# A change to a kernel

A Trainium2 kernel in raw Bass. Each change is traced through the code before it is run; then its result is given, and at the end why.

## The inputs

From the reference program:

~~~python
D_MODEL = 1024
BATCH = 1
SEQ = 128
DEPTH = 2
DEC_BATCH = 1
DEC_SEQ = 1024
PAST_LEN = 128
GRID_W = 64
N_EVEN = (DEPTH + 1) // 2
N_ODD = DEPTH // 2
EPS = 1e-6
NEG = -1e30
CONV_W = 4
D_RNN = D_MODEL // 2
RG_BLOCKS = 8
RG_BLOCK = D_RNN // RG_BLOCKS
RG_C = 8.0
N_HEADS = 8
N_KV = 2
HEAD_DIM = 64
Q_GROUP = N_HEADS // N_KV
WINDOW = 128
ATT_BLOCK = 128
ROPE_AXIS = HEAD_DIM // 2
ROPE_BASE = 10000.0
EVEN_SPLIT = [D_RNN, 2 * D_RNN, 2 * D_RNN + N_HEADS * HEAD_DIM, 2 * D_RNN + (N_HEADS + N_KV) * HEAD_DIM]
EVEN_IN = 2 * D_RNN + (N_HEADS + 2 * N_KV) * HEAD_DIM
EVEN_OUT = D_RNN + N_HEADS * HEAD_DIM
DN_HEADS = 8
DN_DK = 128
DN_DV = 128
DN_CHUNK = 64
DN_HK = DN_HEADS * DN_DK
DN_HV = DN_HEADS * DN_DV
DN_QKV = 2 * DN_HK + DN_HV
ODD_IN = DN_QKV + DN_HV + 4 * DN_HEADS
D_FF = -(-8 * D_MODEL // (3 * 256)) * 256
kernel_name = "hybrid_flow_prefix_rglru_swa_gdn_step"
~~~

The reference program's inputs, by name, type and shape:

~~~text
x_prompt: float32 [1, 128, 1024]
x_sample: float32 [1, 1024, 1024]
c: float32 [1, 1024]
cache_attn_k: float32 [1, 1, 128, 2, 64]
cache_attn_v: float32 [1, 1, 128, 2, 64]
state_rglru: float32 [1, 1, 2, 512]
state_delta: float32 [1, 1, 2, 8, 128, 128]
c_ctx: float32 [1024]
w_mod: float32 [2, 1024, 6144]
b_mod: float32 [2, 6144]
g_mix: float32 [2, 1024]
g_ffn: float32 [2, 1024]
g_final: float32 [1024]
w_in_even: float32 [1, 1024, 1792]
conv_rg: float32 [1, 4, 512]
conv_rg_b: float32 [1, 512]
rg_wa: float32 [1, 2, 8, 64, 64]
rg_ba: float32 [1, 2, 512]
rg_wx: float32 [1, 2, 8, 64, 64]
rg_bx: float32 [1, 2, 512]
rg_lam: float32 [1, 2, 512]
attn_sink: float32 [1, 8]
w_out_even: float32 [1, 1024, 1024]
w_in_odd: float32 [1, 1024, 4128]
conv_dn: float32 [1, 4, 3072]
dn_a_log: float32 [1, 2, 8]
dn_dt_bias: float32 [1, 2, 8]
dn_o_norm: float32 [1, 128]
w_out_odd: float32 [1, 1024, 1024]
w_gu: float32 [2, 1024, 5632]
w_down: float32 [2, 2816, 1024]
~~~

## The kernel

This version passes the check below. Parts that the changes do not touch are left out, as marked.

~~~python
from contextlib import ExitStack
import numpy as np
import concourse.bass as bass
from concourse import mybir
F32 = mybir.dt.float32
F32R = mybir.dt.float32r
BF16 = mybir.dt.bfloat16
ACT = mybir.ActivationFunctionType
ALU = mybir.AluOpType
AX = mybir.AxisListType
ds = bass.ds
P = 128
D = 1024
KC = D // P
TP = 128
TL = 1024
T = TP + TL
NT = T // P
TW = 384
TT = T // TW
EPS = 1e-6
NEG = -1e30
# ... lines 23 to 30 left out
FF_G = FF_CH // 2
# ... lines 32 to 34 left out
FFN_PANELS = 6 * FF_G
STREAM = EVEN_PANELS + OUT_PANELS + FFN_PANELS + 1 + ODD_PANELS + OUT_PANELS + FFN_PANELS
PAD = 2
SH1, SC1, GA1, SH2, SC2, GA2 = range(6)
def three_products(pe, out, wh, wl, xh, xl, first, last):
    pe.matmul(out, wh, xh, start=first, stop=False)
    pe.matmul(out, wh, xl, start=False, stop=False)
    return pe.matmul(out, wl, xh, start=False, stop=last)
class Count:
    def __init__(self, nc, ctx, name):
        self.sem = ctx.enter_context(nc.semaphore(name))
        self.base = 0
    def wait(self, eng, n):
        eng.wait_ge(self.sem, n + self.base)
class Trunk:
    def __init__(self, nc, ctx, I, O):
# ... lines 51 to 56 left out
        self.psum = ctx.enter_context(nc.psum_tensor("psum", [P, 8, 512], F32))
        self.mod = sb("mod", [P, 96, 2])
        self.gain = sb("gain", [P, 5, KC])
        self.ones = sb("ones", [P, P])
        self.ident = sb("ident", [P, P])
        self.onep = sb("one_plus_scale", [P, KC, 2])
# ... lines 63 to 65 left out
        self.wh = [sb(f"panel_high{i}", [P, 1024], F32R) for i in range(2)]
        self.wl = [sb(f"panel_low{i}", [P, 1024], F32R) for i in range(2)]
        self.h_at = self.top
        self.hh = sb("h_high", [P, KC, T], F32R)
        self.hl = sb("h_low", [P, KC, T], F32R)
        self.x_at = self.top
        self.x = sb("x", [P, KC, T])
        self.rest = self.top
        self.hi_chunk = self.h_at
        self.lo_chunk = self.h_at + 4 * KC * T
        def count(name):
            return Count(nc, ctx, name)
        self.raw_full = [count(f"raw_full{i}") for i in range(2)]
        self.split_high = count("split_high")
        self.split_low = count("split_low")
        self.panel_used = count("panel_used")
        self.p0 = 0
        self.modvec_ready = count("modvec_ready")
        self.squared = count("squared")
        self.mean_ready = count("mean_ready")
        self.std_ready = count("std_ready")
        self.rstd_ready = count("rstd_ready")
        self.normed, self.normed_pool = count("normed"), count("normed_pool")
        self.high_ready = count("high_ready")
        self.low_ready = count("low_ready")
        self.low_pool = count("low_pool")
        self.shifted, self.high_pool = count("shifted"), count("high_pool")
        self.set_free = count("set_free")
        self.gate_ready = count("gate_ready")
        self.prod_ready = count("prod_ready")
        self.mid_high = count("mid_high")
        self.mid_low = count("mid_low")
        self.added = count("added")
        self.down_full = count("down_full")
        self.mod_full = [count(f"mod_full{i}") for i in range(2)]
        self.mod_step = count("mod_step")
        self.rows_full, self.rows_ready = count("cond_rows_full"), count("cond_rows_ready")
    def at(self, name, shape, dt, offset):
        return self.nc.alloc_sbuf_tensor_at(name, shape, dt, offset=offset)
    @staticmethod
    def size(shape, dt=F32):
        n = 2 if dt == BF16 else 4
        for x in shape[1:]:
            n *= x
        return n
    def placer(self, stage, offset, end):
        where = [offset]
        def sb(name, shape, dt=F32):
            t = self.at(f"{stage}_{name}", shape, dt, where[0])
            where[0] = (where[0] + self.size(shape, dt) + 31) // 32 * 32
            assert where[0] <= end, (stage, name, where[0] - end)
            return t
        return sb
    def sp_load(self, sp, p, buf):
        sp.wait_ge(self.split_low.sem, p - 1)
        src = self.I["stream"][p] if isinstance(p, int) else self.I["stream"][ds(p, 1)].rearrange("a p n -> p (a n)")
        sp.dma_start(self.raw[buf][:], src).then_inc(self.raw_full[buf].sem, 16)
    def sp_stream(self, sp, n):
        p0 = self.p0
        with sp.Fori(0, n // 2) as g:
            for i in range(2):
                self.sp_load(sp, 2 * g + (p0 + 2 + i), (p0 + i) % 2)
        if n % 2:
            self.sp_load(sp, p0 + n + 1, (p0 + n + 1) % 2)
    def act_split(self, act, p, buf):
        act.wait_ge(self.raw_full[buf].sem, (p + (2 - buf)) * 8)
        if not (isinstance(p, int) and p < 2):
            act.wait_ge(self.panel_used.sem, p - 1)
        act.activation(self.wh[buf][:], self.raw[buf][:], ACT.Copy).then_inc(self.split_high.sem, 1)
    def pool_split(self, pool, p, buf):
# ... lines 136 to 143 stand in the diff
        if n % 2:
            self.pool_split(pool, p0 + n, (p0 + n) % 2)
def segments(t):
    return [(0, TP, 0), (TP, TW - TP, 1)] if t == 0 else [(0, TW, 1)]
FIRST_MOD = 8
MOD_LAYER = 24
class Mod:
    def __init__(self, s, name, offset, pairs=2):
        self.rows = s.at(f"{name}_cond_rows", [P, 2, D], F32, offset)
        self.panels = [s.at(f"{name}_mod_panels{i}", [P, 2, D], F32, offset + 8192 * (i + 1))
                       for i in range(pairs)]
def sp_mod(s, sp, m, g, par):
    if not (isinstance(g, int) and g < FIRST_MOD + 2):
        sp.wait_ge(s.mod_step.sem, 5 * g - 6)
    sp.dma_start(m.panels[par][:], s.I["wmod"][ds(2 * g, 2)].rearrange("a p n -> p a n")
                 ).then_inc(s.mod_full[par].sem, 16)
def dve_mod(s, dve, panels, rows, g):
    for a in range(2):
        for m in range(2):
            n = 2 * a + m
            if n or not isinstance(g, int) or g > 0:
                dve.wait_ge(s.mod_step.sem, 5 * g + n)
            s.nc.vector.tensor_tensor_reduce(
                out=s.psum[:, 6:8, :], in0=panels[:, a, :].rearrange("p (b w) -> p b w", b=2),
                in1=rows[:, m, :].rearrange("p (b w) -> p b w", b=2), scale=1.0, scalar=0.0,
                op0=ALU.mult, op1=ALU.add, accum_out=s.acc[:, a, m:m + 1]).then_inc(s.mod_step.sem, 1)
    dve.wait_ge(s.mod_step.sem, 5 * g + 4)
    to = s.mod[:, ds(2 * g, 2), :]
    dve.tensor_tensor(to, to, s.acc[:], ALU.add).then_inc(s.mod_step.sem, 1)
def dve_mod_ring(s, dve, m, g, par):
    dve.wait_ge(s.mod_full[par].sem, 8 * g - (48 + 8 * par))
    dve_mod(s, dve, m.panels[par], m.rows, g)
class Squares:
    STEPS = 2 * (KC - 1)
    BANKS = (6, 7, 5)
    def __init__(self, s):
        self.s = s
        self.acc, self.sq = (s.at(part, [P, T], F32, s.rest + (8 + i) * 4 * T)
                             for i, part in enumerate(("square_sum", "square")))
    def dve(self, dve, f):
        s, x = self.s, self.s.x[:, f, :]
        if f >= 2:
            s.squared.wait(dve, 2 * f - 1)
        dve.tensor_tensor((self.sq if f else self.acc)[:], x, x, ALU.mult).then_inc(s.squared.sem, 1)
        if 0 < f < KC - 1:
            s.squared.wait(dve, 2 * f)
            dve.tensor_tensor(self.acc[:], self.acc[:], self.sq[:], ALU.add).then_inc(s.squared.sem, 1)
    def pe(self, pe):
        s = self.s
        s.squared.wait(pe, 0)
        for t in range(TT):
            cols = slice(t * TW, (t + 1) * TW)
            pe.matmul(s.psum[:, self.BANKS[t], 0:TW], s.ones[:], self.acc[:, cols], start=True, stop=False)
            pe.matmul(s.psum[:, self.BANKS[t], 0:TW], s.ones[:], self.sq[:, cols], start=False, stop=True
                      ).then_inc(s.mean_ready.sem, 1)
    def done(self):
        self.s.squared.base += self.STEPS
class Norm:
    POOL = (5, 6, 7)
    def __init__(self, s, ctx, layer, which, load=False, squares=None):
        self.s, self.layer, self.which, self.load = s, layer, which, load
        shift, scale = (SH1, SC1) if which == 0 else (SH2, SC2)
        self.squares = squares
        self.sh = (layer * 6 + shift) * 8
        self.sc = (layer * 6 + scale) * 8
        sb = s.placer(f"norm{layer}{which}", s.rest, s.rest + 46080)
        if load:
            self.sq = [sb(f"square{i}", [P, KC, TW]) for i in range(2)]
        self.std = [sb(f"std{i}", [P, TW]) for i in range(TT)]
        self.rstd = [sb(f"rstd{i}", [P, TW]) for i in range(TT)]
        self.xn = sb("x_scaled", [P, KC, TW])
        if load:
            def sem(name):
                return ctx.enter_context(s.nc.semaphore(name))
            self.small = sem("constants_full")
            self.x_full = [sem(f"x_full{t}") for t in range(TT)]
            self.pair_full = [sem(f"first_mod{i}") for i in range(5)]
            self.m = Mod(s, "first", s.h_at, FIRST_MOD)
# ... lines 222 to 224 left out
    def wait_tile(self, eng, t):
        s = self.s
        s.low_ready.wait(eng, (t + 1) * (KC - len(self.POOL)))
        s.low_pool.wait(eng, (t + 1) * len(self.POOL))
    def wait_chunk(self, eng, t, c):
        s, mine = self.s, self.dves()
        if c in self.POOL:
            s.low_pool.wait(eng, t * len(self.POOL) + self.POOL.index(c) + 1)
        else:
            s.low_ready.wait(eng, t * len(mine) + mine.index(c) + 1)
    def sp(self, sp):
        s, I = self.s, self.s.I
        if self.load:
# ... lines 238 to 242 left out
            for g in range(FIRST_MOD):
                sp.dma_start(m.panels[g][:], I["wmod"][2 * g:2 * g + 2].rearrange("a p n -> p a n")
                             ).then_inc(self.pair_full[self.load_of(g)], 16)
                if 2 <= g < 2 + TT:
                    cols = slice((g - 2) * TW, (g - 1) * TW)
                    sp.dma_start(x[:, :, cols], I["x"][:, :, cols]).then_inc(self.x_full[g - 2], 16)
# ... lines 249 to 252 left out
    def act(self, act):
        s, x, psum, load = self.s, self.s.x, self.s.psum, self.load
# ... lines 255 to 277 left out
        if load:
            act.wait_ge(s.raw_full[0].sem, 16)
            act.activation(s.wh[0][:], s.raw[0][:], ACT.Copy).then_inc(s.split_high.sem, 1)
        mine, pools = self.dves(), len(self.POOL)
        def high(t, n):
            c = mine[n]
            s.normed.wait(act, t * len(mine) + n + 1)
            for o, w, i in segments(t):
                a = act.activation(s.hh[:, c, t * TW + o:t * TW + o + w], self.xn[:, c, o:o + w],
# ... lines 287 to 298 left out
        def high_pool(t, n):
            s.shifted.wait(act, t * pools + n + 1)
            act.activation(s.hh[:, self.POOL[n], t * TW:(t + 1) * TW], self.xn[:, self.POOL[n], :], ACT.Copy
                           ).then_inc(s.high_pool.sem, 1)
        for t in range(TT):
# ... lines 304 to 307 left out
    def pe(self, pe):
# ... lines 309 to 312 left out
        for t in range(TT):
            if t >= 2:
                s.std_ready.wait(pe, t - 1)
            for c in range(KC):
                if c % 4 == 0:
                    s.squared.wait(pe, 2 * t + 1 + c // 4)
                mm = pe.matmul(s.psum[:, self.bank(t), 0:TW], s.ones[:], self.sq[t % 2][:, c, :],
                               start=c == 0, stop=c == KC - 1)
            mm.then_inc(s.mean_ready.sem, 1)
    def dves(self):
        return [c for c in range(KC) if c not in self.POOL]
    def pool(self, pool):
        s, pools = self.s, len(self.POOL)
        if self.load:
            s.pool_split(pool, 0, 0)
        for t in range(TT):
            cols = slice(t * TW, (t + 1) * TW)
            s.rstd_ready.wait(pool, t + 1)
            for i, c in enumerate(self.POOL):
                if t:
                    s.low_pool.wait(pool, (t - 1) * pools + i + 1)
                pool.tensor_tensor(self.xn[:, c, :], s.x[:, c, cols], self.rstd[t][:], ALU.mult
                                   ).then_inc(s.normed_pool.sem, 1)
            for i, c in enumerate(self.POOL):
                s.high_pool.wait(pool, t * pools + i + 1)
                pool.tensor_tensor(s.hl[:, c, cols], self.xn[:, c, :], s.hh[:, c, cols].bitcast(F32),
                                   ALU.subtract).then_inc(s.low_pool.sem, 1)
    def dve(self, dve):
        s, x = self.s, self.s.x
        def reciprocal(t):
            s.std_ready.wait(dve, t + 1)
            dve.reciprocal(self.rstd[t][:], self.std[t][:]).then_inc(s.rstd_ready.sem, 1)
        if self.load:
            dve.sem_inc(s.set_free.sem, 2)
            dve.sem_inc(s.added.sem, 2)
            dve.wait_ge(self.small, 16 * 5)
            dve.wait_ge(s.rows_ready.sem, 1)
            for g in range(FIRST_MOD):
                dve.wait_ge(self.pair_full[self.load_of(g)], 16 if g < 2 else 32)
                dve_mod(s, dve, self.m.panels[g], self.m.rows, g)
                for t in {3: (0, 1), FIRST_MOD - 2: (2,)}.get(g, ()):
                    reciprocal(t)
            dve.wait_ge(s.mod_step.sem, 5 * FIRST_MOD)
        for i in range(2):
            v = dve.scalar_tensor_tensor(s.onep[:, :, i], s.mod[:, self.sc:self.sc + KC, i], 1.0,
                                         s.gain[:, 2 * self.layer + self.which, :], ALU.add, ALU.mult)
        v.then_inc(s.modvec_ready.sem, 1)
        s.modvec_ready.wait(dve, 1)
        mine = self.dves()
        for t in range(TT):
            if not self.load:
                reciprocal(t)
            s.rstd_ready.wait(dve, t + 1)
            for n, c in enumerate(mine):
                if t >= 1:
                    s.low_ready.wait(dve, (t - 1) * len(mine) + n + 1)
                for o, w, i in segments(t):
                    v = dve.scalar_tensor_tensor(self.xn[:, c, o:o + w], x[:, c, t * TW + o:t * TW + o + w],
                                                 s.onep[:, c, i:i + 1], self.rstd[t][:, o:o + w],
                                                 ALU.mult, ALU.mult)
                v.then_inc(s.normed.sem, 1)
            for n, c in enumerate(mine):
                s.high_ready.wait(dve, t * len(mine) + n + 1)
                for o, w, i in segments(t):
                    cols = slice(t * TW + o, t * TW + o + w)
                    v = dve.scalar_tensor_tensor(s.hl[:, c, cols], self.xn[:, c, o:o + w],
                                                 s.mod[:, self.sh + c, i:i + 1],
                                                 s.hh[:, c, cols].bitcast(F32), ALU.add, ALU.subtract)
                v.then_inc(s.low_ready.sem, 1)
    def done(self):
        s = self.s
        s.modvec_ready.base += 1
        s.std_ready.base += TT
        s.rstd_ready.base += TT
        s.mean_ready.base += TT
        if self.load:
            s.squared.base += 2 * TT
        for c in (s.normed_pool, s.shifted, s.high_pool, s.low_pool):
            c.base += TT * len(self.POOL)
        for c in (s.normed, s.high_ready, s.low_ready):
            c.base += TT * (KC - len(self.POOL))
def pe_chunk(s, pe, buf, k):
    w = slice(k * P, (k + 1) * P)
    for t in range(TT):
        cols = slice(t * TW, (t + 1) * TW)
        mm = three_products(pe, s.psum[:, t, 0:TW], s.wh[buf][:, w], s.wl[buf][:, w], s.hh[:, k, cols],
                            s.hl[:, k, cols], k == 0, k == KC - 1)
    return mm
def pe_panel(s, pe, p, buf, group, norm=None):
    pe.wait_ge(s.split_low.sem, p + 1)
    for t in range(TT):
        for k in range(KC):
            if norm is not None:
                norm.wait_chunk(pe, t, k)
            mm = three_products(pe, s.psum[:, 3 * group + t, 0:TW], s.wh[buf][:, k * P:(k + 1) * P],
# ... lines 408 to 413 stand in the diff
    return ap.rearrange("p (t w) -> p t w", w=TW)
def row(ap, c):
    return ap[:, c, :] if isinstance(c, int) else ap[:, ds(c, 1), :].rearrange("p a t -> p (a t)")
def in_proj_stage(s, out, n, norm):
    p0 = s.p0
    m = s.mods = Mod(s, "in", s.x_at)
    with s.nc.Block() as block:
        @block.sync
        def _(sp):
            norm.sp(sp)
            norm.wait_tile(sp, TT - 1)
            sp.dma_start(m.rows[:], s.I["cond"]).then_inc(s.rows_full.sem, 16)
            for i in range(2):
                sp_mod(s, sp, m, FIRST_MOD + i, i)
            def body(g):
                for i in range(2):
                    s.sp_load(sp, 2 * g + (p0 + 2 + i), (p0 + i) % 2)
                    sp_mod(s, sp, m, 2 * g + (FIRST_MOD + 2 + i), i)
            with sp.Fori(0, n // 2) as g:
                body(g)
        @block.gpsimd
        def _(pool):
            norm.pool(pool)
            s.pool_stream(pool, n)
        @block.scalar
        def _(act):
            norm.act(act)
            def body(g, rows=False):
                for i in range(2):
                    s.act_split(act, 2 * g + (p0 + i + 1), (p0 + i + 1) % 2)
                    if rows and i == 0:
                        act.wait_ge(s.rows_full.sem, 32)
                        act.activation(m.rows[:], m.rows[:], ACT.Silu).then_inc(s.rows_ready.sem, 1)
                    act.wait_ge(s.panel_used.sem, 2 * g + (p0 + i + 1))
                    act.activation(tiled(row(out, 2 * g + i)), banks(s, i), ACT.Copy
                                   ).then_inc(s.set_free.sem, 1)
            body(0, rows=True)
            with act.Fori(1, n // 2) as g:
                body(g)
        @block.tensor
        def _(pe):
            norm.pe(pe)
            def body(g, norm=None):
                for i in range(2):
                    s.set_free.wait(pe, 2 * g + (i + 1))
                    pe_panel(s, pe, 2 * g + (p0 + i), (p0 + i) % 2, i, norm if i == 0 else None)
            body(0, norm)
            with pe.Fori(1, n // 2) as g:
                body(g)
        @block.vector
        def _(dve):
            norm.dve(dve)
            dve.wait_ge(s.rows_ready.sem, 2)
            with dve.Fori(0, n // 2) as g:
                for i in range(2):
                    dve_mod_ring(s, dve, m, 2 * g + (FIRST_MOD + i), i)
            for i in range(2):
                dve_mod_ring(s, dve, m, n + FIRST_MOD + i, i)
    norm.done()
    s.p0 += n
    s.set_free.base += n
def add_gated(s, dve, f, group, gate):
    xf = row(s.x, f)
    g = [s.mod[:, ds(gate + f, 1), m:m + 1].rearrange("p a b -> p (a b)") for m in range(2)]
    b0 = 3 * group
# ... lines 479 to 482 left out
def out_proj_stage(s, layer, squares, y_last=None, back=None):
    p0, n = s.p0, OUT_PANELS
    reload = layer == 1
    with ExitStack() as ctx:
        if reload:
            x_in = ctx.enter_context(s.nc.semaphore("x_in"))
        block = ctx.enter_context(s.nc.Block())
        @block.sync
        def _(sp):
            if reload:
                sp.dma_start(s.x[:], s.x_dram).then_inc(x_in, 16)
            s.sp_stream(sp, n)
        @block.gpsimd
        def _(pool):
            s.pool_stream(pool, n)
        @block.scalar
        def _(act):
            if reload:
                act.activation(s.hh[:, KC - 1, :], y_last, ACT.Copy).then_inc(back.high, 1)
            with act.Fori(0, n // 2) as g:
                for i in range(2):
                    s.act_split(act, 2 * g + (p0 + i + 1), (p0 + i + 1) % 2)
        @block.tensor
        def _(pe):
            for f in range(n):
                s.set_free.wait(pe, f + 1)
                if reload and f == 0:
                    pe.wait_ge(back.low, KC)
                    pe_chunk(s, pe, p0 % 2, KC - 1).then_inc(s.panel_used.sem, 1)
                else:
                    pe_panel(s, pe, p0 + f, (p0 + f) % 2, f % 2)
        @block.vector
        def _(dve):
            if reload:
                dve.wait_ge(back.high, KC)
                dve.tensor_tensor(s.hl[:, KC - 1, :], y_last, s.hh[:, KC - 1, :].bitcast(F32), ALU.subtract
                                  ).then_inc(back.low, 1)
                dve.wait_ge(x_in, 16)
            for f in range(n):
                dve.wait_ge(s.panel_used.sem, p0 + f + 1)
                add_gated(s, dve, f, f % 2, (layer * 6 + GA1) * 8).then_inc(s.set_free.sem, 1)
                s.set_free.wait(dve, f + 3)
                squares.dve(dve, f)
    squares.done()
    s.p0 += n
    s.set_free.base += n
def ffn_stage(s, layer, norm, squares):
    p0 = s.p0
    gate_vec = (layer * 6 + GA2) * 8
    sb = s.placer(f"ffn{layer}", s.rest, s.rest + 74592)
    mid_h = [sb(f"mid_high{i}", [P, T], F32R) for i in range(4)]
    mid_l = [sb(f"mid_low{i}", [P, T], F32R) for i in range(4)]
    silu = sb("silu_gate", [P, T])
    prod = sb("product", [P, T])
    added, used = s.added, s.panel_used
    has_mod = layer == 0
    if has_mod:
        mods = Mod(s, "ffn", s.rest + 10 * 4 * T)
    MOD0 = MOD_LAYER
    with s.nc.Block() as block:
        def start(j):
            return 6 * j + (p0 - 2)
        @block.sync
        def _(sp):
            norm.sp(sp)
            if has_mod:
                sp.dma_start(mods.rows[:], s.I["cond"]).then_inc(s.rows_full.sem, 16)
                for i in range(2):
                    sp_mod(s, sp, mods, MOD0 + i, i)
            with sp.Fori(0, FFN_PANELS // 6) as g:
                if has_mod:
                    for k in range(2):
                        sp_mod(s, sp, mods, 2 * g + (MOD0 + 2 + k), k)
                for i in range(6):
# ... lines 557 to 572 stand in the diff
                act.activation(tiled(silu[:]), banks(s, 0), ACT.Silu).then_inc(s.gate_ready.sem, 1)
                s.act_split(act, g_panel + 2, buf)
                s.prod_ready.wait(act, c + 1)
                act.activation(mid_h[slot][:], prod[:], ACT.Copy).then_inc(s.mid_high.sem, 1)
            def pair(j, q, par):
                buf = p0 % 2
                hidden(2 * j, 2 * par, q, buf)
                hidden(2 * j + 1, 2 * par + 1, q + 2, buf)
            pair(0, p0, 0)
            with act.Fori(0, (FF_G - 1) // 2) as g:
                for i in range(2):
                    q = 12 * g + (start(1) + 6 * i)
                    pair(2 * g + (1 + i), q, 1 - i)
                    s.act_split(act, q + 5, (p0 + 1) % 2)
                    s.act_split(act, q + 6, p0 % 2)
            for p in range(p0 + FFN_PANELS - 1, p0 + FFN_PANELS + 1):
                s.act_split(act, p, p % 2)
# ... lines 590 to 603 stand in the diff
            def down(j, p, par, last=False):
                for f in range(KC):
                    buf = (p0 + f // 4) % 2
                    if f % 4 == 0:
                        pe.wait_ge(s.split_low.sem, p + (1 + f // 4))
                    if f == 0:
                        s.mid_low.wait(pe, 2 * j + 2)
                    if f < 2 and not last:
                        (s.gate_ready if f == 0 else s.prod_ready).wait(pe, 2 * j + 4)
                    else:
                        added.wait(pe, 8 * j + (f + 1))
                    for t in range(TT):
                        for i in range(2):
                            w = slice((4 * i + f % 4) * P, (4 * i + f % 4 + 1) * P)
                            cols = slice(t * TW, (t + 1) * TW)
                            mm = three_products(pe, s.psum[:, 3 * (f % 2) + t, 0:TW], s.wh[buf][:, w],
                                                s.wl[buf][:, w], mid_h[2 * par + i][:, cols],
                                                mid_l[2 * par + i][:, cols], i == 0, i == 1)
                    if f % 4 == 3:
# ... lines 623 to 629 stand in the diff
                    j, q = 2 * g + (1 + i), 12 * g + (start(1) + 6 * i)
                    for k in range(2):
                        gate_up(2 * j + k, q + 2 * k, 8 * j - 7 if k == 0 else None)
                    down(2 * g + i, q + 4, i)
            last = FF_G - 1
            down(last, p0 + FFN_PANELS - 2, last % 2, True)
        @block.vector
        def _(dve):
            def product(c, u_used):
                s.gate_ready.wait(dve, c + 1)
                dve.wait_ge(used.sem, u_used)
                if not (isinstance(c, int) and c == 0):
                    s.mid_high.wait(dve, c)
                    s.mid_low.wait(dve, c)
                dve.tensor_tensor(tiled(prod[:]), tiled(silu[:]), banks(s, 1), ALU.mult
                                  ).then_inc(s.prod_ready.sem, 1)
            def low(c, slot):
                s.mid_high.wait(dve, c + 1)
                dve.tensor_tensor(mid_l[slot][:], prod[:], mid_h[slot][:].bitcast(F32), ALU.subtract
                                  ).then_inc(s.mid_low.sem, 1)
            def add(j, f, d_used):
                if f % 4 == 3:
                    dve.wait_ge(used.sem, d_used + f // 4)
                else:
                    s.down_full.wait(dve, 6 * j + (f + 1 - f // 4))
                added.wait(dve, 8 * j + (f + 1))
                add_gated(s, dve, f, f % 2, gate_vec).then_inc(added.sem, 1)
# ... lines 657 to 672 stand in the diff
                    for k in range(2):
                        product(2 * j + k, q + (2 + 2 * k))
                        if k == 0:
                            low(2 * j, 2 * (1 - i))
                            if has_mod:
                                for k_ in range(2):
                                    dve_mod_ring(s, dve, mods, 4 * g + (MOD0 + 4 + 2 * i + k_), k_)
                    for f in range(KC):
                        add(2 * g + i, f, q + 5)
                        if f == 1:
                            low(2 * j + 1, 2 * (1 - i) + 1)
            last = FF_G - 1
            for f in range(KC):
                add(last, f, p0 + FFN_PANELS - 1)
                added.wait(dve, 8 * last + f + 3)
                squares.dve(dve, f)
    norm.done()
    squares.done()
    s.p0 += FFN_PANELS
    for c, n in ((s.gate_ready, FF_CH), (s.prod_ready, FF_CH), (s.mid_high, FF_CH), (s.mid_low, FF_CH),
                 (s.down_full, 6 * FF_G), (s.added, 8 * FF_G)):
        c.base += n
def final_stage(s, squares):
    nc, x, psum = s.nc, s.x, s.psum
    sb = s.placer("final", s.rest, s.rest + 64512)
    std = [sb(f"std{i}", [P, TW]) for i in range(2)]
    rstd = [sb(f"rstd{i}", [P, TW]) for i in range(2)]
    with nc.semaphore("y_stored") as y_stored, nc.Block() as block:
        @block.scalar
        def _(act):
            for t in range(TT):
                s.mean_ready.wait(act, t + 1)
                if t >= 2:
                    s.rstd_ready.wait(act, t - 1)
                act.activation(std[t % 2][:], psum[:, Squares.BANKS[t], 0:TW], ACT.Sqrt, bias=s.eps[:, 0:1]
                               ).then_inc(s.std_ready.sem, 1)
        @block.tensor
        def _(pe):
            squares.pe(pe)
        @block.vector
        def _(dve):
            for t in range(TT):
                s.std_ready.wait(dve, t + 1)
                dve.reciprocal(rstd[t % 2][:], std[t % 2][:]).then_inc(s.rstd_ready.sem, 1)
                s.rstd_ready.wait(dve, t + 1)
                for c in range(KC):
                    xt = x[:, c, t * TW:(t + 1) * TW]
                    v = dve.scalar_tensor_tensor(xt, xt, s.gain[:, 4, c:c + 1], rstd[t % 2][:],
                                                 ALU.mult, ALU.mult)
                v.then_inc(s.normed.sem, 1)
        @block.sync
        def _(sp):
            for t in range(TT):
                s.normed.wait(sp, t + 1)
                sp.dma_start(s.O["y"][:, :, t * TW:(t + 1) * TW], x[:, :, t * TW:(t + 1) * TW]
                             ).then_inc(y_stored, 16)
            sp.wait_ge(y_stored, 16 * TT)
            for i in range(2):
                n = (STREAM + PAD + 1 - i) // 2
                sp.wait_ge(s.raw_full[i].sem, 16 * n)
def even_buffer(s):
    return s.at("even", [P, EVEN_PANELS, T], F32, s.rest)
def rg_stage(s, even):
    nc, psum, I = s.nc, s.psum, s.I
# ... lines 737 to 753 left out
    with ExitStack() as ctx:
        def sem(name):
            return ctx.enter_context(nc.semaphore("rg_" + name))
# ... lines 757 to 782 left out
        def _(pe):
# ... lines 784 to 792 left out
            for g in range(RG_CH // 2):
                for i in range(2):
# ... lines 795 to 797 left out
                    for j in range(4):
                        pe.wait_ge(gate_read, 4 * c + (j + 1))
                        for t in range(TT):
# ... lines 801 to 809 left out
        def _(act):
# ... lines 811 to 819 left out
            def front(c, i):
                if not (isinstance(c, int) and c < 2):
# ... lines 822 to 837 left out
                for d in range(2):
                    act.wait_ge(a_ready, 2 * c + (d + 1))
                    if not (isinstance(c, int) and c == 0):
# ... lines 841 to 846 left out
            def high(c, i):
                act.wait_ge(y_step, 2 * c + 2)
                act.activation(row(s.hh, c), xc[i][:], ACT.Copy).then_inc(y_high, 1)
# ... lines 850 to 876 left out
        def _(dve):
# ... lines 878 to 895 left out
            def convolution(c, i):
                xr = row(even, c)
                if not (isinstance(c, int) and c < 2):
# ... lines 899 to 914 left out
            def scans(c, i):
                for d in range(2):
# ... lines 917 to 921 left out
                    for m, (lo, hi) in enumerate(((0, TP), (TP, T))):
                        cols = slice(lo, hi) if d == 0 else slice(hi - 1, lo - 1 if lo else None, -1)
                        v = dve.tensor_tensor_scan(h[:, cols], a[:, cols], b[:, cols],
# ... lines 925 to 934 left out
            def turn(c):
                x = even[:, ds(c + 8, 1), TP:T].rearrange("p a t -> p (a t)")
                dve.wait_ge(turn_full, c + 1)
                if not (isinstance(c, int) and c == 0):
# ... lines 939 to 944 left out
            def low(c, i):
                dve.wait_ge(y_high, c + 1)
                dve.tensor_tensor(row(s.hl, c), xc[i][:], row(s.hh, c).bitcast(F32), ALU.subtract
                                  ).then_inc(chunk_done, 1)
# ... lines 949 to 953 left out
            with dve.Fori(0, RG_CH // 2 - 1) as g:
                for i in range(2):
                    multiplier(2 * g + (i + 1), 1 - i)
                    low(2 * g + i, i)
# ... lines 958 to 961 left out
            low(RG_CH - 2, 0)
# ... lines 963 to 965 left out
            low(RG_CH - 1, 1)
def attention_stage(s, even):
    nc, psum, I = s.nc, s.psum, s.I
# ... lines 969 to 981 left out
    with ExitStack() as ctx:
        def sem(name):
            return ctx.enter_context(nc.semaphore("att_" + name))
# ... lines 985 to 994 left out
        def wait(eng, semaphore, n):
            if not (isinstance(n, int) and n <= 0):
                eng.wait_ge(semaphore, n)
# ... lines 998 to 1093 left out
        def _(pool):
# ... lines 1095 to 1097 left out
            def load_q(i, par):
                wait(pool, s_full, 4 * i - 4)
                cols = ds(i * P, P)
                pool.tensor_copy(q_blk[par][0:HD, 0], even[0:HD, 8:12, cols])
                pool.tensor_copy(q_blk[par][HD:P, 1], even[HD:P, 8:12, cols]).then_inc(q_ready, 1)
# ... lines 1103 to 1109 left out
        def _(act):
# ... lines 1111 to 1126 left out
            def high(i):
                act.wait_ge(y_full, i + 1)
                act.activation(s.hh[:, 4:8, ds(i * P, P)], psum[:, 7, :].rearrange("p (c w) -> p c w", w=P),
# ... lines 1130 to 1146 left out
        def _(dve):
# ... lines 1148 to 1153 left out
            def largest(i, c, prompt, prev=None):
                wide = P if prompt else 512
                two = slice(2 * c, 2 * c + 2)
# ... lines 1157 to 1190 left out
            def low(i):
                cols = ds(i * P, P)
                dve.wait_ge(y_high, i + 1)
                dve.tensor_tensor(s.hl[:, 4:8, cols], psum[:, 7, :].rearrange("p (c w) -> p c w", w=P),
                                  s.hh[:, 4:8, cols].bitcast(F32), ALU.subtract).then_inc(y_low, 1)
            def run(i, par, prev, prompt):
                for c in range(4):
# ... lines 1198 to 1204 left out
                    if prev is not None and c == 3:
                        low(prev)
            def finish(i, par, prompt):
# ... lines 1208 to 1212 left out
                low(i)
# ... lines 1214 to 1219 left out
class Delta:
    def __init__(self, s):
# ... lines 1222 to 1244 left out
        self.low = sb("neg_masks", [P, 2, P], BF16)
# ... lines 1246 to 1249 left out
def decay_stage(s, dn, norm):
    nc, psum, I, p0 = s.nc, s.psum, s.I, s.p0
# ... lines 1252 to 1259 left out
    with ExitStack() as ctx:
        def sem(name):
            return ctx.enter_context(nc.semaphore("decay_" + name))
# ... lines 1263 to 1268 left out
        def _(sp):
            norm.sp(sp)
            sp.dma_start(s.x_dram, s.x[:]).then_inc(stored, 16)
            norm.wait_tile(sp, TT - 1)
            sp.dma_start(dts[:], I["dts"]).then_inc(loaded, 16)
            sp.wait_ge(stored, 16)
            for t, name in ((dn.level, "level"), (dn.low, "low"), (dn.tri, "tri"), (dn.conv, "conv_dn"),
# ... lines 1276 to 1279 left out
        def _(pool):
            norm.pool(pool)
            s.pool_split(pool, p0 + 1, (p0 + 1) % 2)
        @block.tensor
        def _(pe):
            norm.pe(pe)
            s.set_free.wait(pe, 1)
            pe_panel(s, pe, p0, p0 % 2, 0, norm)
# ... lines 1288 to 1299 left out
        def _(act):
            norm.act(act)
            s.act_split(act, p0 + 1, (p0 + 1) % 2)
            act.wait_ge(s.panel_used.sem, p0 + 1)
# ... lines 1304 to 1325 left out
        def _(dve):
            norm.dve(dve)
# ... lines 1328 to 1356 left out
    norm.done()
    s.p0 += 1
    s.set_free.base += 1
class Back:
    def __init__(self, s, ctx):
        self.landed, self.high, self.low = (ctx.enter_context(s.nc.semaphore(f"y_{n}"))
                                            for n in ("landed", "high", "low"))
def delta_stage(s, dn, back):
    nc, psum, I, p0 = s.nc, s.psum, s.I, s.p0
# ... lines 1366 to 1370 left out
    with ExitStack() as ctx:
        def sem(name):
            return ctx.enter_context(nc.semaphore("dn_" + name))
# ... lines 1374 to 1416 left out
        def _(sp):
# ... lines 1418 to 1423 left out
            def body(h, more):
# ... lines 1425 to 1430 left out
                else:
                    sp.wait_ge(s.panel_used.sem, p0 + 4 * DN_H)
                    sp.wait_ge(y_stored, 16 * DN_H)
                    sp.dma_start(s.hl[:, 0:LAST, :].bitcast(F32), s.y_dram).then_inc(back.landed, 16)
# ... lines 1435 to 1447 left out
        def _(pool):
            def mul(out, a, b):
                return pool.tensor_tensor(out, a, b, ALU.mult)
            def split(h, j):
                s.pool_split(pool, 4 * h + (p0 + j), (p0 + j) % 2)
            split(0, 1)
            split(0, 2)
            def body(h, more):
# ... lines 1456 to 1469 left out
                def masked(d, c):
# ... lines 1471 to 1476 left out
                    cols = slice(g * TW, (g + 1) * TW)
                    mul(dn.bm[c % 2].rearrange("p (n w) -> p n w", w=P),
                        dn.wt[d][:, cols].rearrange("p (n w) -> p n w", w=P),
# ... lines 1480 to 1498 left out
                else:
                    for c in range(LAST):
                        pool.wait_ge(back.high, c + 1)
                        hl = s.hl[:, c, :]
                        pool.tensor_tensor(hl, hl.bitcast(F32), s.hh[:, c, :].bitcast(F32), ALU.subtract
                                           ).then_inc(back.low, 1)
            heads(pool, body)
        @block.tensor
        def _(pe):
            def sums(g, t):
                for i in range(TT):
# ... lines 1510 to 1520 left out
            def ahead(p, m0, m1, k_reads):
                for m in range(m0, m1):
                    j, t, k = m // 24, m % 24 // KC, m % KC
                    buf = (p0 + j) % 2
                    if m % 24 == 0:
                        pe.wait_ge(s.split_low.sem, p + (j + 1))
                    if m == 24:
                        pe.wait_ge(k_read, k_reads)
                    mm = three_products(pe, psum[:, t, 0:TW], s.wh[buf][:, k * P:(k + 1) * P],
                                        s.wl[buf][:, k * P:(k + 1) * P], s.hh[:, k, t * TW:(t + 1) * TW],
                                        s.hl[:, k, t * TW:(t + 1) * TW], k == 0, k == KC - 1)
                    if m % 24 == 23:
                        mm.then_inc(s.panel_used.sem, 1)
# ... lines 1534 to 1536 left out
            def body(h, more):
                def panel(j, g):
                    pe_panel(s, pe, 4 * h + (p0 + j), (p0 + j) % 2, g)
# ... lines 1540 to 1681 left out
                if not more:
                    pe.wait_ge(s.split_low.sem, p0 + 4 * DN_H + 1)
                    for c in range(LAST):
                        pe.wait_ge(back.low, c + 1)
# ... lines 1686 to 1688 left out
        def _(act):
            def split(h, j):
                s.act_split(act, 4 * h + (p0 + j), (p0 + j) % 2)
            def used(h, j):
                act.wait_ge(s.panel_used.sem, 4 * h + (p0 + j + 1))
# ... lines 1694 to 1715 left out
            def body(h, more):
# ... lines 1717 to 1781 left out
                for t in range(4):
                    for d in range(2):
                        output((1 + t, 8 - t)[d], 1 + 2 * t + d)
                    if not more:
                        if t == 0:
                            act.wait_ge(back.landed, 16)
                        for c in range(2 * t, min(2 * t + 2, LAST)):
                            act.activation(s.hh[:, c, :], s.hl[:, c, :].bitcast(F32), ACT.Copy
# ... lines 1790 to 1808 left out
        def _(dve):
# ... lines 1810 to 1812 left out
            NQ = len(NORM_Q)
# ... lines 1814 to 1834 left out
            def decay(h, d):
# ... lines 1836 to 1840 left out
                dve.tensor_tensor(by_block(dn.pt[d]), by_block(dn.pt[d]), mask(dn.low[:, d, :], NT), ALU.min
# ... lines 1842 to 1849 left out
            def body(h, more):
                def norm_q(t):
                    cols = slice(t * T // NQ, (t + 1) * T // NQ)
                    std, q = dn.kd[0][:, cols], dn.qn[:, cols]
# ... lines 1854 to 1878 left out
                for d in range(2):
                    for c in range(SLOTS):
                        n = 36 * h + (18 * d + c)
                        g = c % 3
                        cols = slice(g * TW, (g + 1) * TW)
                        dve.wait_ge(d_full, n + 1)
                        if c < SLOTS - NB:
                            dve.tensor_tensor(dn.t[d][:, cols], dn.t[d][:, cols], psum[:, g, 0:TW], ALU.subtract)
                        dve.tensor_tensor(dn.tt[d][:, cols], dn.tt[d][:, cols], psum[:, 3 + g, 0:TW],
# ... lines 1888 to 1956 left out
def pack_delta(f):
# ... lines 1958 to 1964 left out
    low = np.stack([np.where(j <= c, 0, NEG), np.where(j >= c, 0, NEG)], 1)
    tri = np.stack([j <= c, j >= c], 1).astype(np.float32)
    return {
        "level": level.astype(bf), "low": low.astype(bf), "tri": tri,
# ... lines 1969 to 1973 left out
def build(nc, I, O):
    with ExitStack() as ctx:
# ... lines 1976 to 1983 left out
        s.x_dram = nc.dram_tensor("x_spill", [P, KC, T], F32).ap()
        s.y_dram = nc.dram_tensor("y_spill", [P, KC - 1, T], F32).ap()
# ... lines 1986 to 1997 left out
def panels(w):
    w = np.asarray(w)
    return w.reshape(KC, P, -1, P).transpose(2, 1, 0, 3).reshape(-1, P, 1024)
def pack(inp):
# ... lines 2002 to 2008 left out
    def ffn(layer):
        gate_up = panels(f["w_gu"][layer])
        down = f["w_down"][layer].reshape(FF_G, 2, P, 2, D // 2).transpose(0, 3, 2, 1, 4).reshape(-1, P, D)
        order = []
        for j in range(FF_G):
            for c in (2 * j, 2 * j + 1):
                order += [gate_up[c], gate_up[FF_CH + c]]
# ... lines 2016 to 2085 left out
OUTS = {"y": (P, KC, T), "k": (P, TP), "v": (P, TP), "rg": (P, RG_CH, 2), "delta": (DN_H, 2, P, P)}
# ... lines 2087 to 2092 left out
~~~

## The check

Each version is built for the chip and then run in the instruction-level simulator with its race detector on. The run must end, and the outputs must be finite and agree with the reference within bounds. A version can fail by a data race, a semaphore race, a deadlock, NaN or inf, wrong values, a read of memory that it has not written, or a refusal by the build. The simulator fills memory that was never written with NaN and refuses most reads of bytes that still belong to an earlier tile.

## Change 1, to the kernel above

~~~diff
--- before.py
+++ after.py
@@ -136,8 +136,8 @@
         pool.wait_ge(self.split_high.sem, p + 1)
         pool.tensor_tensor(self.wl[buf][:], self.raw[buf][:], self.wh[buf][:].bitcast(F32),
                            ALU.subtract).then_inc(self.split_low.sem, 1)
-    def pool_stream(self, pool, n):
-        p0 = self.p0
+    def pool_stream(self, pool, n, done=0):
+        p0, n = self.p0 + done, n - done
         with pool.Fori(0, n // 2) as g:
             for i in range(2):
                 self.pool_split(pool, 2 * g + (p0 + 1 + i), (p0 + 1 + i) % 2)
@@ -408,6 +408,21 @@
                                 s.wl[buf][:, k * P:(k + 1) * P], s.hh[:, k, t * TW:(t + 1) * TW],
                                 s.hl[:, k, t * TW:(t + 1) * TW], k == 0, k == KC - 1)
     mm.then_inc(s.panel_used.sem, 1)
+def pe_first_panels(s, pe, p, norm):
+    for t in range(TT):
+        cols = slice(t * TW, (t + 1) * TW)
+        for i in range(2):
+            buf = (p + i) % 2
+            if t == 0:
+                pe.wait_ge(s.split_low.sem, p + i + 1)
+            for k in range(KC):
+                if i == 0:
+                    norm.wait_chunk(pe, t, k)
+                w = slice(k * P, (k + 1) * P)
+                mm = three_products(pe, s.psum[:, 3 * i + t, 0:TW], s.wh[buf][:, w], s.wl[buf][:, w],
+                                    s.hh[:, k, cols], s.hl[:, k, cols], k == 0, k == KC - 1)
+            if t == TT - 1:
+                mm.then_inc(s.panel_used.sem, 1)
 def banks(s, group):
     return s.psum[:, 3 * group:3 * group + TT, 0:TW]
 def tiled(ap):
@@ -557,16 +572,19 @@
                     s.sp_load(sp, 6 * g + (p0 + 2 + i), (p0 + i) % 2)
         @block.gpsimd
         def _(pool):
+            s.pool_split(pool, p0 + 1, (p0 + 1) % 2)
             norm.pool(pool)
-            s.pool_stream(pool, FFN_PANELS)
+            s.pool_stream(pool, FFN_PANELS, done=1)
         @block.scalar
         def _(act):
+            s.act_split(act, p0 + 1, (p0 + 1) % 2)
             norm.act(act)
             if has_mod:
                 act.wait_ge(s.rows_full.sem, 48)
                 act.activation(mods.rows[:], mods.rows[:], ACT.Silu).then_inc(s.rows_ready.sem, 1)
             def hidden(c, slot, g_panel, buf):
-                s.act_split(act, g_panel + 1, (buf + 1) % 2)
+                if not (isinstance(c, int) and c == 0):
+                    s.act_split(act, g_panel + 1, (buf + 1) % 2)
                 act.wait_ge(used.sem, g_panel + 1)
                 if not (isinstance(c, int) and c == 0):
                     s.prod_ready.wait(act, c)
@@ -590,14 +608,12 @@
         @block.tensor
         def _(pe):
             norm.pe(pe)
-            def gate_up(c, g_panel, adds=None, first=False):
-                if not (isinstance(c, int) and c == 0):
-                    s.gate_ready.wait(pe, c)
+            def gate_up(c, g_panel, adds=None):
+                s.gate_ready.wait(pe, c)
                 if adds is not None:
                     added.wait(pe, adds)
-                pe_panel(s, pe, g_panel, p0 % 2, 0, norm if first else None)
-                if not (isinstance(c, int) and c == 0):
-                    s.prod_ready.wait(pe, c)
+                pe_panel(s, pe, g_panel, p0 % 2, 0)
+                s.prod_ready.wait(pe, c)
                 if adds is not None:
                     added.wait(pe, adds + 1)
                 pe_panel(s, pe, g_panel + 1, (p0 + 1) % 2, 1)
@@ -623,7 +639,7 @@
                         mm.then_inc(used.sem, 1)
                     else:
                         mm.then_inc(s.down_full.sem, 1)
-            gate_up(0, p0, first=True)
+            pe_first_panels(s, pe, p0, norm)
             gate_up(1, p0 + 2)
             with pe.Fori(0, (FF_G - 1) // 2) as g:
                 for i in range(2):
@@ -657,16 +673,12 @@
             norm.dve(dve)
             if has_mod:
                 dve.wait_ge(s.rows_ready.sem, 3)
-                for k in range(2):
-                    dve_mod_ring(s, dve, mods, MOD0 + k, k)
-            product(0, p0 + 2)
-            low(0, 0)
-            if has_mod:
-                dve_mod_ring(s, dve, mods, MOD0 + 2, 0)
-            product(1, p0 + 4)
-            low(1, 1)
-            if has_mod:
-                dve_mod_ring(s, dve, mods, MOD0 + 3, 1)
+            for c in range(2):
+                product(c, p0 + 2 + 2 * c)
+                low(c, c)
+                if has_mod:
+                    for k in range(2):
+                        dve_mod_ring(s, dve, mods, MOD0 + 2 * c + k, k)
             with dve.Fori(0, (FF_G - 1) // 2) as g:
                 for i in range(2):
                     j, q = 2 * g + (1 + i), 12 * g + (start(1) + 6 * i)
~~~

### Trace

1. The hunks, in diff order.
 - `pool_stream` gains `done`, shifting `p0` and shortening `n`; it touches `wl` and `split_low`.
 - `pe_first_panels` is new: banks `3*i+t`, both `wh`/`wl` buffers, `hh`, `hl`, two `panel_used` increments.
 - FFN Pool queue: `pool_split(p0+1)` moves ahead of `norm.pool`.
 - FFN ScalarE queue: `act_split(p0+1)` moves ahead of `norm.act`, and `hidden(0)` drops it.
 - `gate_up` loses its `c == 0` cases, and its first call becomes `pe_first_panels`.
 - FFN VectorE queue: mods `MOD0`, `MOD0+1` move from before `product(0)` to after `low(0,0)`; `MOD0+2` and `MOD0+3` both follow `low(1,1)`.

2. `pool_stream`. `D_FF` is 2816, so there are 22 chunks, `FF_G` = 11 and `FFN_PANELS` = 66. With `done=1`, n = 65 and the base is p0+1. The 32 loop trips split p0+2, p0+3 first, p0+34, p0+35 at g=16, and p0+64, p0+65 last. The odd tail splits `p0 + n`, which is p0+66 in the original numbering. With p0+1 split up front, each panel is split once. Other callers keep `done=0`.

3. Is the data for the early split of p0+1 available? `act_split` waits `raw_full` for panel p0+1, and `panel_used >= p0`. The preceding out projection runs `sp_stream`, whose loads end at its own p0+n+1, which is this stage's p0+1. Its panels are all used, so `panel_used` reaches p0. Pool then waits `split_high >= p0+2`, which the moved ScalarE split gives. Neither depends on the norm, so this move closes.

4. `pe_first_panels` banks. At t=0 the writes go to banks 0 and 3, at t=1 to 1 and 4, at t=2 to 2 and 5. `Squares.BANKS` is (6, 7, 5), so bank 5 holds the mean of tile 2. Could TensorE overwrite it before ScalarE has read it? Before t=2, i=1, the i=0 pass runs `norm.wait_chunk(pe, 2, k)` for all eight k. Those low parts follow `rstd_ready` and `std_ready` of tile 2, hence the bank 5 read. `bank()` itself is left out, but non-load norms have no `sq` of their own, so the means come from `Squares`. This closes.

5. Counter order there. The p0 increment rides the last matmul of t=2, i=0, and the p0+1 increment the last of t=2, i=1. The Trainium skill's TensorE page says matmuls start and complete in program order, so `panel_used` = p0+1 means panel p0 is wholly done. `hidden(0)` then reads banks 0 to 2 while TensorE may write bank 5: different banks. Panel p0+2 overwrites only buffer p0%2, which is no longer read. `gate_up(1)` waits `gate_ready` 1 and `prod_ready` 1 before rewriting groups 0 and 1.

6. Reuse of the norm area. `silu` lies on the old square sum, `mid_high0` on `std`. Both are written after `panel_used >= p0+1`, which follows every norm chunk. This closes too.

7. The VectorE hunk. Mod order stays 24, 25, 26, 27, and ring parity stays k. The open question is who waits for mods 24 and 25 to finish. On entry, in_proj has done mods 8 to 23 (14 panels plus two), so with the first eight `mod_step` is 24*5 = 120.

8. SP in layer 0: `sp_mod(MOD0+0)` waits 5*24-6 = 114 and `sp_mod(MOD0+1)` waits 119; both pass. Next comes the loop, whose first trip begins with `sp_mod(s, sp, mods, 2 * g + (MOD0 + 2 + k), k)`. For mod 26 that waits `mod_step >= 5*26-6 = 124`, and for mod 27 it waits 129. Only after both does `for i in range(6)` reach `sp_load(... 6 * g + (p0 + 2 + i) ...)`. So panel p0+2 is not requested until VectorE has read mods 24 and 25.

9. VectorE now does `product(0, p0+2)`, then `low(0, 0)`, then mod 24. `product(0)` needs `gate_ready` 1 and `panel_used` p0+2, both met from panels p0 and p0+1. `low(0, 0)` waits `s.mid_high.wait(dve, 1)`.

10. ScalarE in `hidden(0, 0, p0, buf)`: Silu with `gate_ready`, then `s.act_split(act, g_panel + 2, buf)`, then `prod_ready`, then the `mid_high` activation. The split of p0+2 waits `raw_full`. Taking p0+2 even with buf 0, the target is (p+2)*8 = 16*(p/2+1), which is exactly the load of panel p itself; p0+1 was the last one the previous stage requested. So `mid_high` is not issued until panel p0+2 has landed.

11. The chain closes on itself. SP holds the load of p0+2 until `mod_step` is 124 and then 129. VectorE reaches those only after `low(0,0)`, which needs `mid_high` 1. ScalarE issues `mid_high` only after splitting p0+2, which needs that load. `mod_step` stays at 120 and every queue is in order. In the old order mods 24 and 25 came before `product(0)`, needing only SP's first two loads and the rows, so SP was released.

12. Can anything break the cycle? `mod_step` is incremented in FFN only by `dve_mod`, and raw panels are loaded in this block only by `sp_load`. Pool waits on `split_high` for p0+2 and TensorE on `split_low` p0+3 in `gate_up(1)`; both are downstream. The ScalarE rows activation precedes `hidden`, so it does not help. The cycle does not depend on timing.

13. Forecast: panel interleaving, banks and split counts hold up, but in layer 0's FFN stage SP, ScalarE and VectorE wait on each other on every schedule. No race is found ahead of it. The run is expected to stop in that block as a deadlock.

Verdict before the run: it deadlocks (chance of passing: 3 in 100).

### Result

The version deadlocked.

~~~text
DeadlockException: Deadlock detected!
simulate(): machine quiescent with 42 timeline(s) still parked — deadlock:
  core 0 I-14063: parked on SemWait { wait: SyncWait { sync_type: semaphore, id: 126, ant_name: Some("mod_step"), wait_mode: sem_ge_reg, wait_value: None, wait_reg: Some("SP_tmp_3763") }, receive_overhead_ns: 0 }
  core 0 I-3891: parked on SemWait { wait: SyncWait { sync_type: semaphore, id: 102, ant_name: Some("split_high"), wait_mode: sem_ge_reg, wait_value: None, wait_reg: Some("Pool_tmp_3888") }, receive_overhead_ns: 35 }
  core 0 I-3991: parked on SemWait { wait: SyncWait { sync_type: semaphore, id: 100, ant_name: Some("raw_full0"), wait_mode: sem_ge_imm, wait_value: Some(208), wait_reg: None }, receive_overhead_ns: 4 }
  core 0 I-4318: parked on SemWait { wait: SyncWait { sync_type: semaphore, id: 103, ant_name: Some("split_low"), wait_mode: sem_ge_imm, wait_value: Some(25), wait_reg: None }, receive_overhead_ns: 29 }
[cut]
~~~

## Trying a fix

Step 11 found this cycle. With p0 = 22, `raw_full0` 208 is ScalarE's wait for panel 24; `split_low` 25 is TensorE's. SP is parked on `mod_step`, Pool on `split_high`; the rest is cut. SP must load p0+2 before mods 26 and 27, keeping VectorE's new order.

~~~diff
--- before.py
+++ after.py
@@ -566,9 +566,9 @@
                     sp_mod(s, sp, mods, MOD0 + i, i)
             with sp.Fori(0, FFN_PANELS // 6) as g:
-                if has_mod:
-                    for k in range(2):
-                        sp_mod(s, sp, mods, 2 * g + (MOD0 + 2 + k), k)
                 for i in range(6):
                     s.sp_load(sp, 6 * g + (p0 + 2 + i), (p0 + i) % 2)
+                    if has_mod and i == 0:
+                        for k in range(2):
+                            sp_mod(s, sp, mods, 2 * g + (MOD0 + 2 + k), k)
         @block.gpsimd
         def _(pool):
~~~

Panel p0+2 can land first, so `mid_high`, `low(0, 0)` and mods 24 and 25 proceed and release SP. The new risk is a later cycle: trip g first needs panel 6g+p0 split, which `hidden(2g)` does before its `mid_high`, ahead of the mods that trip supplies. Counts, ring slots and memory stay the same. A race in the new panel order, hidden by the deadlock, is the remaining doubt. Chance of passing: 89 in 100.

The patched version passed the check.

The run confirms that loading panel p0+2 before mods 26 and 27 ends the deadlock, and that no race or wrong value stood behind it in the simulator; the patched version was not run on a chip. The patch cures the fault and keeps the whole change. It gives up only the place of two mod requests ahead of one panel load in each of SP's trips in layer 0. Loading p0+3 first as well would, by the code, also do.

## Why change 1 failed

The deciding rule comes from the code: each queue runs in order, so waits that form a cycle across queues never end. Before the change, mods 24 and 25 preceded `product(0, p0 + 2)` and needed only loads that SP had already issued, so VectorE released SP. A chip would hang too (not run); the debugging page of the Trainium skill lists unsatisfiable semaphore waits as a cause.

The trace in hindsight. The forecast was right. Step 11 decided it, joining SP's wait in step 8, `low(0, 0)` in step 9 and the split before `mid_high` in step 10. Step 4 rested in part on the left-out `bank()`. The patched version leaves the panel interleaving, early split and bank use of steps 2 to 6 as they were, and it passed, which settles those doubts in the simulator.

To carry over. When work is moved later on one queue, list which other queue's wait its increments release, and check whether that queue issues, behind that wait, a load or other work that the moved work now depends on, directly or through further queues.
